# A change to a kernel

A Trainium2 kernel in Tile. Each change is traced through the code before it is run; then its result is given, and at the end why.

## The inputs

From the reference program:

~~~python
D_MODEL = 2048
BATCH = 1
SEQ = 1024
DEPTH = 1
CHUNK = 64
Q_BLOCK = 128
GROUP_W = 512
D_MIX = 4 * GROUP_W
EPS = 1e-6
NEG = -1e30
GMLP_BLOCK = 128
A_GROUPS = 4
A_GDIM = GROUP_W // A_GROUPS
B_HEADS = 8
B_HDIM = GROUP_W // B_HEADS
IDX_HEADS = 8
IDX_DIM = 64
TOPK_MAX = 256
T5_BUCKETS = 32
T5_MAX_DIST = 128
C_HEADS = 4
C_NOPE = 128
C_ROPE = 64
C_VDIM = GROUP_W // C_HEADS
C_QK = C_NOPE + C_ROPE
Q_LORA = 384
KV_LORA = 128
ROPE_BASE = 10000.0
D_HEADS = 8
D_HDIM = GROUP_W // D_HEADS
D_LEFT_CHUNKS = 8
D_BAND = (D_LEFT_CHUNKS + 1) * CHUNK
REL_CLIP = 128
IN_SIZES = (
    GROUP_W, GROUP_W, GROUP_W,
    GROUP_W, B_HDIM, B_HDIM, IDX_HEADS * IDX_DIM, IDX_DIM, IDX_HEADS, GROUP_W,
    Q_LORA, KV_LORA, C_ROPE, GROUP_W,
    GROUP_W, GROUP_W, GROUP_W, GROUP_W,
)
IN_COLS = sum(IN_SIZES)
kernel_name = "chunk_causal_hybrid_head_groups"
_first_inputs = setup_inputs
_narrow_inputs = setup_inputs
~~~

The reference program's inputs, by name, type and shape:

~~~text
x: float32 [1, 1024, 2048]
t5_bias: float32 [32, 8]
norm_g: float32 [1, 2048]
w_in: float32 [1, 2048, 6408]
a_v_gain: float32 [1, 512]
a_ws: float32 [1, 4, 128, 128]
a_bs: float32 [1, 4, 128]
b_q_gain: float32 [1, 64]
b_k_gain: float32 [1, 64]
c_qa_gain: float32 [1, 384]
c_kva_gain: float32 [1, 128]
c_w_qb: float32 [1, 384, 768]
c_w_kvb: float32 [1, 128, 1024]
c_q_gain: float32 [1, 192]
c_k_gain: float32 [1, 192]
d_q_gain: float32 [1, 64]
d_k_gain: float32 [1, 64]
d_rel_bias: float32 [1, 257, 8]
w_out: float32 [1, 2048, 2048]
~~~

## The kernel

This version passes the check below. Parts that the changes do not touch are left out, as marked.

~~~python
import math
from contextlib import ExitStack
import numpy as np
import concourse.bass as bass
import concourse.tile as tile
from concourse import mybir
F32 = mybir.dt.float32
F32R = mybir.dt.float32r
BF16 = mybir.dt.bfloat16
I32 = mybir.dt.int32
AF = mybir.ActivationFunctionType
ALU = mybir.AluOpType
AX = mybir.AxisListType
PSUM = bass.MemoryType.PSUM
P = 128
SEQ = 1024
DM = 2048
KT = DM // P
NB = SEQ // P
# ... lines 20 to 23 left out
A_U, A_V, A_Z = 0, 512, 1024
B_Q, B_K, B_IQ, B_IK, B_Z = 1536, 2048, 2176, 2688, 2760
C_Q, C_KR, C_Z = 3272, 3784, 3848
D_Q, D_K, D_V, D_Z = 4360, 4872, 5384, 5896
GA, GB, GC, GD = 0, 512, 1024, 1536
# ... lines 29 to 48 left out
class Driver:
    def __init__(self):
        self.t = 0.0
        self.threads = []
        self.busy = False
    def spawn(self, gen):
        th = [0.0, gen, None]
        self.threads.append(th)
        return th
# ... lines 58 to 73 left out
    def pump(self):
        if self.busy:
            return
        self.busy = True
        moved = True
        while moved:
            moved = False
            for th in list(self.threads):
                if self.ready(th):
                    if not self.step(th):
                        self.threads.remove(th)
                    moved = True
                    break
        self.busy = False
    def until(self, cond):
        while not cond():
            self.pump()
            if not cond():
                self.t += 0.2
    def window(self, gens, n):
        gens = iter(gens)
        active, more = [], True
        while True:
            while more and len(active) < n:
                g = next(gens, None)
                if g is None:
                    more = False
                else:
                    active.append([self.t, g, None])
            if not active:
                return
            hit = next((th for th in active if self.ready(th)), None)
            if hit is None:
# ... lines 107 to 110 left out
def build(tc, i, out, dbg=None):
    nc = tc.nc
    V, A, T, G, S = nc.vector, nc.scalar, nc.tensor, nc.gpsimd, nc.sync
    ctx = ExitStack()
    pool = lambda name, **kw: tc.tile_pool(name=name, bufs=kw.pop("bufs", 1), **kw)
    hi_prio = tc.high_priority
    drv = Driver()
    done = set()
    x_d, w_in, w_out = i["x"], i["w_in"], i["w_out"]
    dr = {}
# ... lines 121 to 127 stand in the diff
    qd_d = dram("qd_d", [SEQ, 512])
    kd_d = dram("kd_d", [SEQ, 512])
    vd_d = dram("vd_d", [SEQ, 512])
    cl_d = dram("cl_d", [SEQ, 512])
    qk_d = dram("qk_d", [SEQ, 8 * 192])
    vc_d = dram("vc_d", [SEQ, 512])
    av_d = dram("av_d", [SEQ, 512])
    kn_d = dram("kn_d", [SEQ, 64])
    bv_d = dram("bv_d", [SEQ, 64])
    kr_d = dram("kr_d", [SEQ, 64])
    t5_d = dram("t5_d", [8, 384])
    bd_d = dram("bd_d", [8, 384])
    t5_r = dram("t5_r", [8, P, 384])
    bd_r = dram("bd_r", [8, P, 384])
    pt_d = dram("pt_d", [SEQ, DM])
    tp = ctx.enter_context(pool("tp", side="right"))
    cp = ctx.enter_context(pool("cp"))
    sp = ctx.enter_context(pool("sp"))
    wp = ctx.enter_context(pool("wp"))
    pp = ctx.enter_context(pool("pp", space=PSUM))
    pa = ctx.enter_context(pool("pa", space=PSUM))
# ... lines 149 to 151 left out
    def abank(lat):
        while freed[0] > drv.t:
            yield freed[0] - drv.t
        freed.append(drv.t + lat)
        del freed[0]
        return bank()
    def obank():
        return pa.tile([P, 512], F32, tag="po", name="po", bufs=1)
# ... lines 160 to 162 left out
    def tok(ap, c0, n, m=None):
        v = ap.rearrange("(b p) c -> p b c", p=P)[:, :, c0:c0 + n]
        return v if m is None else v[:, 2 * m:2 * m + 2, :]
    def mm(o, l, r, start, stop):
        n = r.free_size()
        drv.t += n * 1.67e-3 if r.dtype == F32 else max(0.107, n * (0.42e-3 if n >= 256 else 1.67e-3))
        T.matmul(o, l, r, start=start, stop=stop, skip_group_check=True)
# ... lines 170 to 172 left out
    def rsqrt(dst, a, t, V=nc.vector):
# ... lines 174 to 184 left out
        V = eng or nc.vector
# ... lines 186 to 194 left out
        V.tensor_reduce(ss, sq, axis=AX.X, op=ALU.add)
        r = rms_scale(ss, m, d)
        V.tensor_tensor(dst, src, r.unsqueeze(2).to_broadcast([P, m, d]), op=ALU.mult)
        V.tensor_tensor(dst, dst, gain[:, None, :].to_broadcast([P, m, d]), op=ALU.mult)
    def split(hi, lo, src):
        A.copy(hi, src)
        V.tensor_tensor(lo, src, hi.bitcast(F32), op=ALU.subtract)
# ... lines 202 to 206 left out
    def split_half(hi, lo, ps, a=0):
# ... lines 208 to 214 left out
        for src, cname, dst, rows, at, o in jobs:
# ... lines 216 to 220 left out
        for src, cname, dst, rows, at, o in jobs:
# ... lines 222 to 228 left out
    def big(tag, name):
        return tp.tile([P, 4, 512], F32R, tag=tag, name=name, bufs=8)
    xh = [[big("th", "xh") for _ in range(2)] for _ in range(4)]
    xl = [[big("tl", "xl") for _ in range(2)] for _ in range(4)]
# ... lines 233 to 236 left out
    with pool("pr") as pr:
# ... lines 238 to 241 left out
        def load_sw(k):
            tag, n, ty = (("wr", 2, F32), ("wh", 3, F32R), ("wl", 3, F32R))[k // 2 % 3]
            raw = wp.tile([P, 2, 256], ty, tag=tag, name="sw", bufs=n).bitcast(F32)
            rows = w_in[k * P:(k + 2) * P]
# ... lines 246 to 248 left out
        def split_sw(k, raw):
            hi = swh[:, k:k + 2, 0:256]
# ... lines 251 to 253 left out
        def small(b, k0=0, k1=KT):
            if k0 == 0:
                banks[b] = pp.tile([P, 512], F32, tag="pp", name="pp", bufs=4)
            po = banks[b]
# ... lines 258 to 264 left out
        def load(b):
            xt = pr.tile([P, KT, P], F32, tag="xt", name="xt", bufs=3)
            for q in range(4):
                S.dma_start(xt[:, 4 * q:4 * q + 4],
                            x_d[b * P:(b + 1) * P, q * 512:(q + 1) * 512].rearrange("p (k c) -> p k c", k=4))
            return [xt[:, 4 * q:4 * q + 4] for q in range(4)]
# ... lines 271 to 277 left out
        def scale(x4, ss, s1, eng=G):
# ... lines 279 to 284 left out
        def flip(b, x4):
            for q in range(4):
# ... lines 287 to 289 left out
                bs = slice((b % 4) * P, (b % 4 + 1) * P)
                split(xh[q][b // 4][:, :, bs], xl[q][b // 4][:, :, bs], ps.rearrange("p (j c) -> p j c", j=4))
        xs = [load(0)]
        S.dma_start(gb, row_bc(i["norm_g"], DM).rearrange("p (k c) -> p k c", k=KT))
        xs.append(load(1))
        S.dma_start(iwr, w_in[:, B_IK + 64:B_IK + 72].rearrange("(k p) c -> p k c", p=P))
        raws = [load_sw(k) for k in range(0, 8, 2)]
        xs.append(load(2))
        raws += [load_sw(k) for k in range(8, KT, 2)]
# ... lines 299 to 301 left out
        scale(*n0, V)
        n1 = sums(xs[1])
        split(swh[:, :, 256:264], swl[:, :, 256:264], iwr)
        jobs = {0: [], 1: [(0, 0, 8), (1, 0, 8)], 2: [(0, 8, KT), (1, 8, KT)]}
        for b in range(NB):
            flip(b, xs[b])
            if b + 3 < NB:
                xs.append(load(b + 3))
            if b == 0:
                scale(*n1, V)
                for k in range(0, 8, 2):
                    split_sw(k, raws[k // 2])
            if b == 1:
                for k in range(8, KT, 2):
                    split_sw(k, raws[k // 2])
            if b + 2 < NB:
                scale(*sums(xs[b + 2]))
            for j in jobs.get(b, [(b - 1, 0, KT)]):
                small(*j)
        guard.__exit__(None, None, None)
        job = bias_tables(pr.tile([P, KT, P], F32, tag="xt", name="xt", bufs=3).rearrange("p k c -> p (k c)"))
        next(job)
# ... lines 324 to 330 stand in the diff
        G.memset(m, 0.0)
        G.memset(m[rows, c0:c0 + 64], NEG)
        return m
    def gain_tile(pl, src, d, name, scale=None, off=0):
        t = pl.tile([P, d], F32, name=name)
        S.dma_start(t, row_bc(src, d, off))
        if scale is not None:
            V.tensor_scalar(t, t, scale, None, op0=ALU.mult)
# ... lines 339 to 342 left out
    def load_w(k, c0):
        early = c0 == B_IQ and k < 4
        with (ExitStack() if early else hi_prio()):
            raw = wp.tile([P, 2, 256], F32, tag="wr", name="wr", bufs=2)
            S.dma_start(raw, w_in[k * P:(k + 2) * P, c0:c0 + 256].rearrange("(k p) c -> p k c", p=P))
            hi = wp.tile([P, 2, 256], F32R, tag="wh", name="wh", bufs=3)
            lo = wp.tile([P, 2, 256], F32R, tag="wl", name="wl", bufs=3)
            A.copy(hi, raw)
            G.tensor_tensor(lo, raw, hi.bitcast(F32), op=ALU.subtract)
        return hi, lo
    def banks4():
        return [pp.tile([P, 512], F32, tag="pp", name="pp", bufs=4) for _ in range(4)]
    def project(c0, evac):
        pss = banks4()
        for k in range(0, KT, 2):
            wh, wl = load_w(k, c0)
            turns = [(kq, b) for kq in range(2) for b in range(NB)]
            if k in (0, KT - 2):
                turns.sort(key=lambda v: (v[1] // 2, v[0], v[1]))
            for kq, b in turns:
                kk = k + kq
                o = pss[b // 2][:, (b % 2) * 256:(b % 2) * 256 + 256]
                h, l = xtok(xh, kk, b), xtok(xl, kk, b)
                mm(o, h, wh[:, kq], kk == 0 and b % 2 == 0, False)
                mm(o, h, wl[:, kq], False, False)
                mm(o, l, wh[:, kq], False, kk == KT - 1 and b % 2 == 1)
                if b % 2:
                    drv.pump()
        for m in range(4):
            evac(m, pss[m].rearrange("p (b c) -> p b c", b=2))
    def project_t(c0, evac, before=None):
        pss = banks4()
        for k in range(0, KT, 2):
            wh, wl = load_w(k, c0)
            turns = [(kq, j, hf) for kq in range(2) for j in range(2) for hf in range(2)]
            if k in (0, KT - 2):
                turns.sort(key=lambda v: (v[1], v[2], v[0]))
            for kq, j, hf in turns:
                kk = k + kq
                o = pss[2 * j + hf]
                cs = slice(j * P, (j + 1) * P)
                h, l = xh[kk // 4][hf][:, kk % 4], xl[kk // 4][hf][:, kk % 4]
                mm(o, wh[:, kq, cs], h, kk == 0, False)
                mm(o, wh[:, kq, cs], l, False, False)
                mm(o, wl[:, kq, cs], h, False, kk == KT - 1)
                drv.pump()
        if before is not None:
            before()
        for j in range(2):
            for hf in range(2):
                evac(j, hf, pss[2 * j + hf])
    def htile():
        return hp.tile([P, 512], F32, tag="hs", name="hs", bufs=5)
    def ttile():
        return hp.tile([P, 512], F32, tag="ht", name="ht", bufs=1)
    pair = lambda t: t.rearrange("p (b c) -> p b c", b=2)
    def stage(m, ps):
        h = pair(htile())
# ... lines 401 to 416 stand in the diff
                h = stage(m, ps)
                if gain is not None:
                    q = pair(ttile())
                    f = lambda t: t.rearrange("p b (h d) -> p (b h) d", d=64)
                    norm_heads(f(h), f(h), f(q), 8, 64, gain)
                S.dma_start(tok(dst, 256 * c, 256, m), h)
            project(c0 + 256 * c, evac)
    def duo(pl, src, c0, n, bufs=1):
        t = pl.tile([P, NB, P], F32, tag="duo", name="duo", bufs=bufs)[:, :, 0:n]
        S.dma_start(t, tok(src, c0, n))
        return t
    def turn(t, f, lat=2.6):
        for hf in range(2):
            ps = yield from abank(lat)
            for j in range(4):
                v = t[:, 4 * hf + j]
                tr(ps[:v.shape[-1], j * P:(j + 1) * P], v)
            f(slice(512 * hf, 512 * hf + 512), ps)
    def softmax(sS, s_lo, pieces, score, add):
        mx = sp.tile([P, 4], F32, tag="mx", name="mx", bufs=6)
        nm = sp.tile([P, 2], F32, tag="nm", name="nm", bufs=6)
        for n, (s0, w) in enumerate(pieces):
            ps = yield from abank(1.4 + 1.1e-3 * w)
            score(ps[:, :w], s0, w)
            V.tensor_tensor_reduce(sS[:, s0 - s_lo:s0 - s_lo + w], ps[:, :w], add(s0, w), 1.0, LOW,
# ... lines 442 to 445 left out
        A.activation(sS[:, :tot], sS[:, :tot], AF.Exp, bias=nm[:, 0:1], accum_out=den[:, 0:1])
        V.reciprocal(den[:, 1:2], den[:, 0:1])
        G.tensor_scalar(sS[:, :tot], sS[:, :tot], den[:, 1:2], 0.5, op0=ALU.mult, op1=ALU.mult)
    def cut(w):
        return [w] if w <= 512 else [(w // 2 + 127) // P * P, w - (w // 2 + 127) // P * P]
    def runs(s0, end, near):
        out_ = []
        if end - near > s0:
            for w in cut(end - near - s0):
                out_.append((s0, w))
# ... lines 456 to 460 left out
        g = pl.tile([P, 256], F32, tag="gs", name="gs", bufs=2)
# ... lines 462 to 468 left out
    def flow(pl, idx, groups, vs, state, fresh):
        yield lambda: state["turned"] == idx
        n, pend = 0, []
        while n < len(groups) or pend:
            if n < len(groups) and state["pend"] < 2:
                part = list(groups[n:n + 2])
                if len(part) == 2 and (part[0][1][1] is None or part[1][1][0] is None):
                    part.reverse()
                ps = yield from abank(2.6)
                ph = pl.tile([P, 512], F32R, tag="ph", name="ph", bufs=2)
                plo = pl.tile([P, 512], F32R, tag="pl", name="pl", bufs=2)
                full = []
                for a, (s, ins, c0) in enumerate(part):
                    for slot, src in enumerate(ins):
                        c = 256 * a + P * slot
                        if src is None:
                            for t in (ph, plo):
                                G.memset(t[:, c:c + P].bitcast(F32), 0.0)
                        else:
                            tr(ps[:, c:c + P], src)
                            full.append(c)
                cs = slice(full[0], full[-1] + P)
                split(ph[:, cs], plo[:, cs], ps[:, cs])
                state["pend"] += 1
                last = max(drv.t + 2.2, pend[-1][0] + 0.9 if pend else 0.0)
                pend.append((last, part, ph, plo))
                n += 2
                if n >= len(groups):
# ... lines 497 to 502 left out
            at, part, ph, plo = pend.pop(0)
            if fresh:
                at = max(at, state["free"])
            if at > drv.t:
                yield at - drv.t
            if fresh:
                state["po"], state["first"], fresh = obank(), True, False
            for a, (s, ins, c0) in enumerate(part):
                o = state["po"][:, c0:c0 + 256]
                mm(o, vs[:, s], ph[:, 256 * a:256 * a + 256], state["first"], False)
# ... lines 513 to 522 stand in the diff
    score = ip.tile([P, SOFF[NB]], F32, name="score")
    ik = ikpool.__enter__()
    ikh = ik.tile([P, SEQ], F32R, name="ikh")
    ikl = ik.tile([P, SEQ], F32R, name="ikl")
    with pool("ik") as kp:
        V.tensor_scalar(iw, so[:, :, 256:264], float(8 ** -0.5) * 0.125, None, op0=ALU.mult)
        for _ in turn(so[:, :, 128:192], lambda s, ps: split_half(ikh[:, s], ikl[:, s], ps)):
            pass
# ... lines 531 to 533 left out
        kq = kp.tile([P, NB, 64], F32, name="kq")
        norm_heads(kn, so[:, :, 0:64], kq, NB, 64, bk_gain)
# ... lines 536 to 539 left out
    for src, dst in ((t5_d, t5_r), (bd_d, bd_r)):
        S.dma_start(dst, bass.AP(src.tensor, src.offset, [[384, 8], [0, P], [1, 384]]))
    iqp = iqpool.__enter__()
    iq_tiles = {}
    def project_iq():
        for c in range(2):
            def evac(j, hf, ps):
                if j == hf == 0:
                    drv.until(lambda: c == 0 or "idx0" in done)
                    for hh in range(4):
                        iq_tiles[4 * c + hh] = iqp.tile([P, SEQ], F32R, tag="iqs", name="iqs", bufs=4)
                s = slice(512 * hf, 512 * hf + 512)
                a, b_ = iq_tiles[4 * c + 2 * j], iq_tiles[4 * c + 2 * j + 1]
                with hi_prio():
                    split(a[0:64, s], a[64:128, s], ps[0:64])
                    split(b_[64:128, s], b_[0:64, s], ps[64:128])
            project_t(B_IQ + 256 * c, evac)
            done.add(("iq", c))
    def index_thread():
        for c in range(2):
            yield lambda: ("iq", c) in done
            yield 3.0
            for b in range(2, NB):
                for hh in range(4):
                    hd = 4 * c + hh
                    s0 = 0
# ... lines 566 to 579 left out
    def topk(ip, maskb):
# ... lines 581 to 585 left out
        R = ip.tile([P, nq], I32, name="R")
        cand = ip.tile([P, nq], I32, name="cand")
        need = ip.tile([P, nq], F32, name="need")
        t1 = ip.tile([P, SEQ], BF16, name="t1")
# ... lines 590 to 592 left out
        def count(b, th, op, other=False):
# ... lines 594 to 603 left out
        V.tensor_scalar(mi, cnt, TOPK, None, op0=ALU.is_lt)
# ... lines 605 to 615 left out
        for b in range(2, NB):
            n = P * (b + 1)
            th = R.bitcast(F32)[:, b - 2:b - 1]
# ... lines 619 to 621 left out
            V.tensor_scalar(e1[:, :n], sc, th, None, op0=ALU.is_equal)
            V.tensor_tensor_scan(cum[:, :n], e1[:, :n], e1[:, :n], 0.0, op0=ALU.add, op1=ALU.max)
            V.scalar_tensor_tensor(e1[:, :n], cum[:, :n], need[:, b - 2:b - 1], e1[:, :n], op0=ALU.is_le, op1=ALU.mult)
            V.tensor_tensor(t1[:, :n], t1[:, :n], e1[:, :n], op=ALU.add)
            V.tensor_scalar(maskb[:, SOFF[b]:SOFF[b] + n], t1[:, :n], -NEG, NEG, op0=ALU.mult, op1=ALU.add)
            yield 5.0
    def b_attention(ap, maskb):
        kkh = ap.tile([P, SEQ], F32R, name="kkh")
        kkl = ap.tile([P, SEQ], F32R, name="kkl")
# ... lines 631 to 635 left out
        state = {"n": 0, "scored": 0, "turned": 0, "pend": 0, "free": 0.0}
        def unit(idx, hp_, b):
            yield lambda: hp_ in heads and state["scored"] == idx and state["turned"] >= idx - 1
            gs, qs = heads[hp_]
# ... lines 640 to 642 left out
            for a in range(2):
                sS.append(ap.tile([P, SEQ], F32, tag="sS", name="sS", bufs=4))
                if b >= 2:
                    gm = ap.tile([P, 256], F32, tag="gm", name="gm", bufs=2)
                    G.tensor_tensor(gm, gs[a], maskb[:, SOFF[b + 1] - 256:SOFF[b + 1]], op=ALU.add)
                else:
                    gm = gs[a]
                def score_(ps, s0, w):
                    q = qs[a][:, b * P:(b + 1) * P]
                    mm(ps, q, kkh[:, s0:s0 + w], True, False)
                    mm(ps, q, kkl[:, s0:s0 + w], False, True)
                def add_(s0, w):
                    return gm[:, 256 - w:] if s0 + w == W else maskb[:, SOFF[b] + s0:SOFF[b] + s0 + w]
                yield from softmax(sS[a], 0, runs(0, W, near), score_, add_)
            state["scored"] += 1
            yield 3.3 + 3.4 * W / 1024
            groups = [(s, [t[:, s * P:(s + 1) * P] for t in sS], 256 * (b % 2)) for s in range(b + 1)]
            yield from flow(ap, idx, groups, vs, state, b % 2 == 0)
# ... lines 661 to 667 stand in the diff
                f = lambda v, a: v.rearrange("p (b h c) -> p b h c", b=2, h=2)[:, :, a]
                with hi_prio():
                    A.copy(t, po[64:128])
# ... lines 671 to 677 stand in the diff
        def setup(hp_):
            nat = duo(ap, qb_d, P * hp_, P)
            gs = [skew(ap, t5_r, 2 * hp_ + a) for a in range(2)]
            yield 3.5 if hp_ else 10.0
            yield lambda: state["scored"] >= 8 * hp_
            qs = [ap.tile([P, SEQ], F32R, tag="qs", name="qs", bufs=2) for _ in range(2)]
            yield from turn(nat, lambda s, ps: stack2(qs[0][:, s], qs[1][:, s], ps), 4.0)
            yield 2.0
            heads[hp_] = (gs, qs)
# ... lines 687 to 692 left out
        yield from drv.window(units, 4)
    def d_attention(ap):
        state = {"n": 0, "scored": 0, "turned": 0, "pend": 0, "free": 0.0}
        cm = edge_mask(ap, 384, slice(64, 128), 0)
        heads, vals = {}, {}
        def unit(idx, h, m):
# ... lines 699 to 702 left out
            for b in blocks:
                t = ap.tile([P, 640], F32, tag="sS", name="sS", bufs=4)
                lo, end = P * max(0, b - 4), P * (b + 1)
                near = min(end, 256)
                def score_(ps, s0, w):
                    q = qs[:, b * P:(b + 1) * P]
                    mm(ps, q, kh[:, s0:s0 + w], True, False)
                    mm(ps, q, kl[:, s0:s0 + w], False, True)
                def add_(s0, w):
                    if s0 + w == end:
                        return g[:, 256 - w:]
                    return cm[:, 0:w] if b >= 4 else cm[:, 64:64 + w]
                yield from softmax(t, lo, runs(lo, end, near), score_, add_)
                sS.append(t)
                lows.append(lo // P)
            state["scored"] += 1
            yield 4.8
            groups = []
            for s in range(lows[0], blocks[1] + 1):
                ins = [t[:, (s - lo) * P:(s - lo + 1) * P] if lo <= s <= b else None
                       for t, lo, b in zip(sS, lows, blocks)]
                groups.append((s, ins, 256 * (m % 2)))
            yield lambda: h in vals
            yield from flow(ap, idx, groups, vals[h], state, m % 2 == 0)
            if m % 2:
# ... lines 728 to 742 stand in the diff
            nat = duo(ap, kd_d, P * hp_, P)
            yield 3.5
            yield lambda: state["scored"] >= 8 * hp_
            gs = [skew(ap, bd_r, 2 * hp_ + a) for a in range(2)]
            kh = [ap.tile([P, SEQ], F32R, tag="kh", name="kh", bufs=2) for _ in range(2)]
            kl = [ap.tile([P, SEQ], F32R, tag="kl", name="kl", bufs=2) for _ in range(2)]
            def halves(s, ps):
                for a in range(2):
# ... lines 751 to 756 left out
            qs = [ap.tile([P, SEQ], F32R, tag="qs", name="qs", bufs=2) for _ in range(2)]
# ... lines 758 to 760 left out
            for a in range(2):
                heads[2 * hp_ + a] = (gs[a], kh[a], kl[a], qs[a])
# ... lines 763 to 771 left out
        yield from drv.window(units, 4)
    def lora():
        with pool("lw") as lp, ExitStack() as lctx:
# ... lines 775 to 787 left out
            with pool("lr") as lr:
                for k in range(4):
                    raw = lr.tile([P, 1024], F32, tag="lraw", name="lraw", bufs=2)
# ... lines 791 to 801 left out
            def pre(b):
                yield lambda: len(got) + 2 > b
                rows = slice(b * P, (b + 1) * P)
# ... lines 805 to 823 left out
            def main(b):
# ... lines 825 to 827 left out
                rows = slice(b * P, (b + 1) * P)
                ch, cl = ready[b]
                qk = lp.tile([P, 8, 192], F32, tag="qk", name="qk", bufs=2)
                S.dma_start(qk[:, 4, 128:192], kr_d[rows])
                vs = lp.tile([P, 4, P], F32, tag="vs", name="vs", bufs=1)
                for n in range(2):
                    ps = yield from abank(6.0)
                    cs = slice(384 * n, 384 * n + 384)
# ... lines 836 to 840 left out
                for n in range(2):
                    ps = yield from abank(5.0)
                    cs = slice(512 * n, 512 * n + 512)
# ... lines 844 to 866 left out
                t1, t2, t3 = (f[:, 256 * n:256 * n + 256].rearrange("p (h d) -> p h d", d=32) for n in range(3))
                t4 = lp.tile([P, 256], F32, tag="t4", name="t4", bufs=1).rearrange("p (h d) -> p h d", d=32)
# ... lines 869 to 879 left out
    def c_attention(ap):
        state = {"n": 0, "scored": 0, "turned": 0, "pend": 0, "free": 0.0}
# ... lines 882 to 888 left out
        def unit(idx, h, b):
# ... lines 890 to 893 left out
            def score_(ps, s0, w):
# ... lines 895 to 899 left out
                mm(ps, qrs[:, qsl], krl[:, ksl], False, True)
            def add_(s0, w):
                return cm[:, 576 - w:576] if s0 + w == W else cm[:, 0:w]
# ... lines 903 to 907 left out
            while t0 <= b or pend:
                if t0 <= b and state["pend"] < 2:
# ... lines 910 to 914 left out
                    A.copy(pT[:, :tn * P], ps[:, :tn * P])
                    state["pend"] += 1
                    pend.append((drv.t + 1.4, t0, tn, pT))
# ... lines 918 to 925 left out
                at, t1, tn, pT = pend.pop(0)
                if fresh:
                    at = max(at, state["free"])
                if at > drv.t:
                    yield at - drv.t
                if fresh:
                    state["po"], state["first"], fresh = obank(), True, False
                for j in range(tn):
                    mm(state["po"][:, (b % 4) * P:(b % 4 + 1) * P], v[:, t1 + j], pT[:, j * P:(j + 1) * P],
                       state["first"], False)
                    state["first"] = False
                state["pend"] -= 1
# ... lines 938 to 946 stand in the diff
        def setup(h):
            t = nat(192 * h)
            yield 3.5 if h else 13.0
            yield lambda: state["scored"] >= 8 * h
            qnh, qnl, qrs = big1("qnh"), big1("qnl"), big1("qrs")
            yield from turn(t[:, :, 0:128], lambda s, ps: split(qnh[:, s], qnl[:, s], ps))
            yield from turn(t[:, :, 128:192], lambda s, ps: stack(qrs[:, s], ps))
            t = nat(768 + 192 * h)
# ... lines 955 to 958 left out
            yield from turn(t[:, :, 0:128], lambda s, ps: split(knh[:, s], knl[:, s], ps))
# ... lines 960 to 970 left out
        yield from drv.window(units, 4)
    def a_mix(ap):
# ... lines 973 to 980 left out
        ps = yield from abank(1.6)
        for g in range(4):
            tr(ps[:, g * P:(g + 1) * P], ws[:, g])
        A.copy(wT, ps.rearrange("p (g i) -> p g i", g=4))
        G.memset(wT[64:128, :, 0:64], 0.0)
        grp = ug_d.rearrange("(g p) t -> p g t", p=P)
        def unit(b):
            rows = slice(b * P, (b + 1) * P)
# ... lines 989 to 999 left out
            for g in range(4):
                mm(ps[:, g * P:(g + 1) * P], vt[:, g * P:(g + 1) * P], wT[:, g], g == 0, g == 3)
# ... lines 1002 to 1004 left out
            S.dma_start(grp[:, :, rows], f(t))
        yield from drv.window([unit(b) for b in range(NB)], 3)
    def mixers():
# ... lines 1008 to 1010 left out
        mpool = pool("mk", side="right")
# ... lines 1012 to 1015 left out
        yield lambda: "bq" in done
# ... lines 1017 to 1019 left out
        done.add("yb")
        yield lambda: "cq" in done
        yield from lora()
        yield lambda: "dz" in done
        yield 14.0
        with pool("da") as ap:
            yield from d_attention(ap)
        done.add("yd")
        yield lambda: "cz" in done
        with pool("ca") as ap:
            yield from c_attention(ap)
        done.add("yc")
        yield lambda: "au" in done
        with pool("aa") as ap:
# ... lines 1034 to 1055 stand in the diff
        project(C_Q + 256 * c, evac)
# ... lines 1057 to 1111 stand in the diff
                    split_y(kt, S2, a11)
                    split_y(kt, S1, a22)
# ... lines 1114 to 1130 stand in the diff
        S.dma_start(t, w_out[r0:r0 + 256, c0:c0 + 512].rearrange("(k p) c -> p k c", p=P))
        return t[:, :, 0:256], t[:, :, 256:512]
    def split_w(src):
        hi = wp.tile([P, 2, 256], F32R, tag="wh", name="wh", bufs=3)
        lo = wp.tile([P, 2, 256], F32R, tag="wl", name="wl", bufs=3)
        A.copy(hi, src)
        G.tensor_tensor(lo, src, hi.bitcast(F32), op=ALU.subtract)
        return hi, lo
    def product(pss, at, ws, start):
        for h in range(2):
            wh, wl = ws[h]
            turns = [(kq, j) for kq in range(2) for j in range(4)]
            if h == 1:
                turns.sort(key=lambda v: (v[1] // 2, v[0], v[1]))
            for kq, j in turns:
                yh, yl = (t[:, at[1], j * P:(j + 1) * P] for t in slots[2 * h + kq][at[0]])
                o = pss[j // 2][:, 256 * (j % 2):256 * (j % 2) + 256]
                mm(o, yh, wh[:, kq], start and h == kq == 0 and j % 2 == 0, False)
                mm(o, yh, wl[:, kq], False, False)
                mm(o, yl, wh[:, kq], False, False)
    def rows_of(t, jp):
        return slice(512 * t + 256 * jp, 512 * t + 256 * jp + 256)
    def out_unit(g1, g2, c0, src, dst, rp, last):
        cs = slice(c0, c0 + 512)
        ks1 = [load_wo(g1, h, c0) for h in range(2)]
        ks2 = [load_wo(g2, h, c0) for h in range(2)]
        res = {}
        for jp in range(2):
            for t in range(2):
                res[t, jp] = rp.tile([P, 2, 512], F32, tag="xr", name="xr", bufs=4)
                S.dma_start(res[t, jp], src[rows_of(t, jp), cs].rearrange("(j p) c -> p j c", p=P))
        ws = {}
        with hi_prio():
            ws["b11"] = [split_w(b11) for b11, _ in ks1]
            t2 = []
            for (b11, b12), (_, b22) in zip(ks1, ks2):
                t2.append(op.tile([P, 2, 256], F32, tag="t2", name="t2", bufs=2))
                V.tensor_tensor(b11, b12, b11, op=ALU.subtract)
                V.tensor_tensor(t2[-1], b22, b11, op=ALU.subtract)
            ws["t2"] = [split_w(t) for t in t2]
            ws["t1"] = [split_w(b11) for b11, _ in ks1]
            ws["b21"] = [split_w(b21) for b21, _ in ks2]
            for (_, b12), (_, b22) in zip(ks1, ks2):
                V.tensor_tensor(b12, b22, b12, op=ALU.subtract)
            ws["t3"] = [split_w(b12) for _, b12 in ks1]
            for (b21, _), t in zip(ks2, t2):
                V.tensor_tensor(b21, b21, t, op=ALU.subtract)
            ws["t4"] = [split_w(b21) for b21, _ in ks2]
            ws["b22"] = [split_w(b22) for _, b22 in ks2]
# ... lines 1180 to 1182 left out
        def add(t, n, pss):
            for jp in range(2):
                o = res[t, jp][:, :, 256 * n:256 * n + 256]
                V.tensor_tensor(o, o, f(pss[jp]), op=ALU.add)
        product(X, A11, ws["b11"], True)
        for jp in range(2):
            p1 = rp.tile([P, 512], F32, tag="p1", name="p1", bufs=2)
            A.copy(p1, X[jp])
            for t, n in ((0, 1), (1, 1), (1, 0)):
                o = res[t, jp][:, :, 256 * n:256 * n + 256]
                V.tensor_tensor(o, o, f(p1), op=ALU.add)
        product(Y, S2, ws["t2"], True)
        add(0, 1, Y)
        product(Z, S1, ws["t1"], True)
        add(1, 1, Z)
        product(X, A12, ws["b21"], False)
        add(0, 0, X)
        product(Y, S3, ws["t3"], False)
        add(1, 1, Y)
        add(1, 0, Y)
        product(W, A22, ws["t4"], True)
        add(1, 0, W)
        product(Z, S4, ws["b22"], False)
        def store(t, jp, n0, n1):
            cs = slice(c0 + 256 * n0, c0 + 256 * n1)
            S.dma_start(dst[rows_of(t, jp), cs].rearrange("(j p) c -> p j c", p=P),
                        res[t, jp][:, :, 256 * n0:256 * n1])
        for jp in range(2):
            store(1, jp, 0, 2)
        if last:
            for jp in range(2):
                store(0, jp, 0, 1)
        add(0, 1, Z)
        for jp in range(2):
# ... lines 1217 to 1225 stand in the diff
            out_unit(g1, g2, 512 * c, x_d if n == 0 else pt_d, pt_d if n == 0 else out, rp, n == 1 and c == 3)
    if dbg is not None:
        for k, v in dbg.items():
            S.dma_start(v, dr[k])
    ctx.close()
_SHAPES = {
    "x": (1024, 2048), "t5_bias": (32, 8), "norm_g": (1, 2048), "w_in": (2048, 6408), "a_v_gain": (1, 512),
    "a_ws": (4, 128, 128), "a_bs": (4, 128), "b_q_gain": (1, 64), "b_k_gain": (1, 64), "c_qa_gain": (1, 384),
# ... lines 1234 to 1240 left out
def kernel(**inputs):
# ... lines 1242 to 1246 left out
    given.update(shape_constants())
# ... lines 1248 to 1250 left out
    out = nc.dram_tensor("out_0", (SEQ, DM), F32, kind="ExternalOutput").ap()
    trace(nc, aps, out)
    r = run_bass_kernel_spmd(nc, [arrays], core_ids=[0])
    return r.results[0]["out_0"].reshape(1, SEQ, DM)
~~~

## The check

Each version is built for the chip and then run in the instruction-level simulator with its race detector on. The run must end, and the outputs must be finite and agree with the reference within bounds. A version can fail by a data race, a semaphore race, a deadlock, NaN or inf, wrong values, a read of memory that it has not written, or a refusal by the build. The simulator fills memory that was never written with NaN and refuses most reads of bytes that still belong to an earlier tile. Tile gives a tile its slot at its first write; tiles of one tag take their slots in the order in which the code first writes them, while other ready work may be reordered; a deadlock over slots is found when the kernel is built.

## Change 1, to the kernel above

~~~diff
--- before.py
+++ after.py
@@ -121,7 +121,8 @@
     def dram(name, shape):
         dr[name] = tc.dram_tile(shape, F32, name=name)
         return dr[name]
-    sz_d = dram("sz_d", [2048, SEQ])
+    xt_d = dram("xt_d", [2048, SEQ])
+    ct_d = dram("ct_d", [2560, SEQ])
     y_d = dram("y_d", [2048, SEQ])
     ug_d = dram("ug_d", [512, SEQ])
     qb_d = dram("qb_d", [SEQ, 512])
@@ -324,7 +325,7 @@
         next(job)
         small(NB - 1)
     cp = ctx.enter_context(pool("cq"))
-    hctx, yctx = ExitStack(), ExitStack()
+    hctx = ExitStack()
     hp = hctx.enter_context(pool("hp"))
     def edge_mask(pl, n, rows, c0):
         m = pl.tile([P, n], F32, name="em")
@@ -401,16 +402,6 @@
         with hi_prio():
             A.copy(h, ps)
         return h
-    def project_gate(c0, g0):
-        for c in range(2):
-            def evac(j, hf, ps):
-                h = htile()
-                with hi_prio():
-                    A.activation(h, ps, AF.Tanh, scale=0.5)
-                    V.scalar_tensor_tensor(h, h, 1.0, ps, op0=ALU.add, op1=ALU.mult)
-                r0 = g0 + 256 * c + P * j
-                S.dma_start(sz_d[r0:r0 + P, 512 * hf:512 * hf + 512], h)
-            project_t(c0 + 256 * c, evac)
     def project_heads(c0, dst, gain):
         for c in range(2):
             def evac(m, ps):
@@ -513,10 +504,6 @@
                 state["first"] = False
                 mm(o, vs[:, s], plo[:, 256 * a:256 * a + 256], False, False)
             state["pend"] -= 1
-    def gate(pl, row, c0, n):
-        z = pl.tile([P, n], F32, tag="z", name="z", bufs=1)
-        S.dma_start(z, sz_d[row:row + P, c0:c0 + n])
-        return z
     SOFF = {b: sum(P * (c + 1) for c in range(2, b)) for b in range(2, NB + 1)}
     ipool, ikpool, iqpool = pool("ip"), pool("ikk"), pool("iq")
     ip = ipool.__enter__()
@@ -661,7 +648,6 @@
             if b % 2:
                 po = state["po"]
                 row = GB + P * hp_
-                z = gate(ap, row, P * (b - 1), 256)
                 t = ap.tile([P, 512], F32, tag="yt", name="yt", bufs=1)[0:64]
                 y = ap.tile([P, 256], F32, tag="y", name="y", bufs=1)
                 state["free"] = drv.t + 2.8
@@ -671,7 +657,6 @@
                     for a in range(2):
                         V.tensor_tensor(y[64 * a:64 * a + 64].rearrange("p (b c) -> p b c", b=2),
                                         f(po[0:64], a), f(t, a), op=ALU.add)
-                V.tensor_tensor(y, y, z, op=ALU.mult)
                 S.dma_start(y_d[row:row + P, P * (b - 1):P * (b + 1)], y)
             state["n"] += 1
         heads = {}
@@ -728,15 +713,12 @@
                 po = state["po"]
                 r0, c0 = 64 * (h % 2), 512 * (m // 2)
                 row = GD + 64 * h
-                z = ap.tile([P, 512], F32, tag="z", name="z", bufs=1)
-                S.dma_start(z[r0:r0 + 64], sz_d[row:row + 64, c0:c0 + 512])
                 t = ap.tile([P, 512], F32, tag="yt", name="yt", bufs=1)[0:64]
                 y = ap.tile([P, 512], F32, tag="y", name="y", bufs=1)
                 state["free"] = drv.t + 2.8
                 with hi_prio():
                     A.copy(t, po[64:128])
                     V.tensor_tensor(y[r0:r0 + 64], po[0:64], t, op=ALU.add)
-                V.tensor_tensor(y[r0:r0 + 64], y[r0:r0 + 64], z[r0:r0 + 64], op=ALU.mult)
                 S.dma_start(y_d[row:row + 64, c0:c0 + 512], y[r0:r0 + 64])
             state["n"] += 1
         def setup(hp_):
@@ -938,9 +920,9 @@
             if b % 4 == 3:
                 state["free"] = drv.t + 1.6
                 row, c0 = GC + P * h, P * (b - 3)
-                z = gate(ap, row, c0, 512)
                 y = ap.tile([P, 512], F32, tag="y", name="y", bufs=1)
-                V.tensor_tensor(y, state["po"], z, op=ALU.mult)
+                with hi_prio():
+                    A.copy(y, state["po"])
                 S.dma_start(y_d[row:row + P, c0:c0 + 512], y)
             state["n"] += 1
         heads = {}
@@ -1034,22 +1016,33 @@
             yield from a_mix(ap)
         done.add("am")
     drv.spawn(mixers())
-    def gelu2(ps, r):
-        t, h = r(ttile()), r(htile())
-        with hi_prio():
-            A.copy(h, ps)
+    def gelu2(ps, r, h=None):
+        t = r(ttile())
+        if h is None:
+            h = r(htile())
+            with hi_prio():
+                A.copy(h, ps)
         A.activation(t, h, AF.Square)
         V.tensor_scalar(t, t, 0.044715, 1.0, op0=ALU.mult, op1=ALU.add)
         V.tensor_tensor(t, t, h, op=ALU.mult)
         A.activation(t, t, AF.Tanh, scale=math.sqrt(2.0 / math.pi))
         V.scalar_tensor_tensor(h, t, 1.0, h, op0=ALU.add, op1=ALU.mult)
         return h
+    def store_x():
+        yield 30.0
+        for kk in range(KT):
+            for hf in range(2):
+                t = htile()
+                G.tensor_tensor(t, xh[kk // 4][hf][:, kk % 4].bitcast(F32), xl[kk // 4][hf][:, kk % 4].bitcast(F32),
+                                op=ALU.add)
+                S.dma_start(xt_d[kk * P:(kk + 1) * P, 512 * hf:512 * hf + 512], t)
+                yield 9.0
+        done.add("xt")
+    drv.spawn(store_x())
     project_iq()
     project_heads(B_Q, qb_d, bq_gain)
-    project_gate(B_Z, GB)
     done.add("bq")
     project_heads(D_V, vd_d, None)
-    project_gate(D_Z, GD)
     for c in range(2):
         def evac(m, ps):
             S.dma_start(tok(cl_d, 256 * c, 256, m), stage(m, ps))
@@ -1057,55 +1050,25 @@
     done.add("cq")
     project_heads(D_K, kd_d, dk_gain)
     project_heads(D_Q, qd_d, dq_gain)
-    done.add("dz")
-    project_gate(C_Z, GC)
-    done.add("cz")
+    done.update(("dz", "cz"))
+    drv.until(lambda: "xt" in done)
     for c in range(2):
         def evac(m, ps):
             S.dma_start(tok(av_d, 256 * c, 256, m), gelu2(ps, pair))
         project(A_V + 256 * c, evac)
-    for c in range(2):
-        def evac(j, hf, ps):
-            r0 = 256 * c + P * j
-            S.dma_start(ug_d[r0:r0 + P, 512 * hf:512 * hf + 512], gelu2(ps, lambda t: t))
-        project_t(A_U + 256 * c, evac)
-    done.add("au")
-    yp = None
-    for c in range(2):
-        def evac(j, hf, ps):
-            r0, cs = 256 * c + P * j, slice(512 * hf, 512 * hf + 512)
-            t = yp.tile([P, 512], F32, tag="ug", name="ug", bufs=4)
-            S.dma_start(t, ug_d[r0:r0 + P, cs])
-            h = htile()
-            with hi_prio():
-                A.activation(h, ps, AF.Tanh, scale=0.5)
-                V.scalar_tensor_tensor(h, h, 1.0, ps, op0=ALU.add, op1=ALU.mult)
-                V.tensor_tensor(h, h, t, op=ALU.mult)
-            S.dma_start(y_d[GA + r0:GA + r0 + P, cs], h)
-        def before():
-            nonlocal yp
-            if yp is None:
-                drv.until(lambda: "am" in done and not drv.threads)
-                yp = yctx.enter_context(pool("yp"))
-        project_t(A_Z + 256 * c, evac, before)
     A11, S2, S1, A12, S3, A22, S4 = (0, 0), (0, 1), (0, 2), (0, 3), (1, 0), (1, 1), (1, 2)
-    op = ctx.enter_context(pool("op", side="right"))
     slots = {}
     def split_y(kt, at, src):
         hi, lo = (t[:, at[1]] for t in slots[kt][at[0]])
         split(hi, lo, src)
-    def load_y(g, kt):
-        t = op.tile([P, SEQ], F32, tag="ys", name="ys", bufs=3)
-        S.dma_start(t, y_d[512 * g + P * kt:512 * g + P * (kt + 1)])
-        return t
-    def prepare(g1, g2, part):
+    def prepare(load, part):
         for kt in range(4):
             slots.setdefault(kt, {})[part] = (big("th", "yh"), big("tl", "yl"))
         with hi_prio():
             if part == 0:
                 for kt in range(4):
-                    q, r = load_y(g1, kt), load_y(g2, kt)
-                    a11, a21, a12, a22 = q[:, 0:512], q[:, 512:1024], r[:, 0:512], r[:, 512:1024]
+                    a11, a21 = load(0, kt)
+                    a12, a22 = load(1, kt)
                     split_y(kt, A11, a11)
                     V.tensor_tensor(a22, a21, a22, op=ALU.add)
                     V.tensor_tensor(a11, a22, a11, op=ALU.subtract)
@@ -1114,17 +1077,140 @@
                     split_y(kt, A12, a12)
                 return
             for kt in range(4):
-                q = load_y(g1, kt)
-                V.tensor_tensor(q[:, 0:512], q[:, 0:512], q[:, 512:1024], op=ALU.subtract)
-                split_y(kt, S3, q[:, 0:512])
+                a11, a21 = load(0, kt)
+                V.tensor_tensor(a11, a11, a21, op=ALU.subtract)
+                split_y(kt, S3, a11)
             for kt in range(4):
-                r = load_y(g2, kt)
-                a12, a22 = r[:, 0:512], r[:, 512:1024]
+                a12, a22 = load(1, kt)
                 split_y(kt, A22, a22)
                 V.tensor_tensor(a12, a12, a22, op=ALU.subtract)
                 for t in slots[kt][1]:
                     V.tensor_tensor(a12, a12, t[:, S3[1]].bitcast(F32), op=ALU.add)
                 split_y(kt, S4, a12)
+    def load_x(chunk):
+        def load(k, kt):
+            r0 = 1024 * chunk + 512 * k + P * kt
+            ts = htile(), htile()
+            for hf, t in enumerate(ts):
+                S.dma_start(t, xt_d[r0:r0 + P, 512 * hf:512 * hf + 512])
+            return ts
+        return load
+    def split_t(src):
+        hi, lo = (wp.tile([P, 4, P], F32R, tag=tag, name=tag, bufs=3) for tag in ("wh", "wl"))
+        A.copy(hi, src)
+        G.tensor_tensor(lo, src, hi.bitcast(F32), op=ALU.subtract)
+        return hi, lo
+    def half_unit(chunk, c0, row, raw, acc, evac):
+        k1, k2 = (raw[:, 2 * k:2 * k + 2].rearrange("p a c -> p (a c)").rearrange("p (k c) -> p k c", k=4)
+                  for k in range(2))
+        with hi_prio():
+            for k, t in ((0, k1), (1, k2)):
+                r0 = 1024 * chunk + 512 * k
+                S.dma_start(t, w_in[r0:r0 + 512, c0:c0 + 256].rearrange("(k p) c -> p k c", p=P))
+            b11, b12, b21, b22 = k1[:, :, 0:P], k1[:, :, P:256], k2[:, :, 0:P], k2[:, :, P:256]
+            t2 = wp.tile([P, 512], F32, tag="wr", name="t2", bufs=2).rearrange("p (k c) -> p k c", k=4)
+            w = {"b11": split_t(b11)}
+            V.tensor_tensor(b11, b12, b11, op=ALU.subtract)
+            V.tensor_tensor(t2, b22, b11, op=ALU.subtract)
+            w["t2"] = split_t(t2)
+            w["t1"] = split_t(b11)
+            w["b21"] = split_t(b21)
+            V.tensor_tensor(b12, b22, b12, op=ALU.subtract)
+            w["t3"] = split_t(b12)
+            V.tensor_tensor(b21, b21, t2, op=ALU.subtract)
+            w["t4"] = split_t(b21)
+            w["b22"] = split_t(b22)
+        rows = [slice(row + P * n, row + P * n + P) for n in range(2)]
+        if chunk:
+            for t in range(2):
+                for n in range(2):
+                    S.dma_start(acc[:, 2 * t + n], ct_d[rows[n], 512 * t:512 * t + 512])
+        a, b, c, d = banks4()
+        c11, c12, c21, c22 = (acc[:, n] for n in range(4))
+        def product(o, at, wn, start):
+            wh, wl = w[wn]
+            for kt in range(4):
+                h, l = (t[:, at[1]] for t in slots[kt][at[0]])
+                mm(o, wh[:, kt], h, start and kt == 0, False)
+                mm(o, wh[:, kt], l, False, False)
+                mm(o, wl[:, kt], h, False, False)
+                drv.pump()
+        def add(o, x, ps):
+            with hi_prio():
+                V.tensor_tensor(o, x, ps, op=ALU.add)
+        product(a, A11, "b11", True)
+        p1 = wp.tile([P, 512], F32, tag="wr", name="p1", bufs=2)
+        with hi_prio():
+            A.copy(p1, a)
+            if chunk:
+                for o in (c12, c22, c21):
+                    G.tensor_tensor(o, o, p1, op=ALU.add)
+        base = (lambda o: o) if chunk else (lambda o: p1)
+        product(c, S2, "t2", True)
+        add(c12, base(c12), c)
+        product(b, S1, "t1", True)
+        add(c22, base(c22), b)
+        product(a, A12, "b21", False)
+        if chunk:
+            add(c11, c11, a)
+        else:
+            with hi_prio():
+                A.copy(c11, a)
+        product(c, S3, "t3", False)
+        add(c22, c22, c)
+        add(c21, base(c21), c)
+        product(d, A22, "t4", True)
+        add(c21, c21, d)
+        product(b, S4, "b22", False)
+        add(c12, c12, b)
+        for n, t in ((0, 0), (1, 1), (0, 1), (1, 0)):
+            o, ts = acc[:, 2 * t + n], slice(512 * t, 512 * t + 512)
+            if chunk:
+                evac(o, P * n, ts)
+            else:
+                S.dma_start(ct_d[rows[n], ts], o)
+    def gate_with(src, s0, y0):
+        def evac(o, r0, ts):
+            y, h = htile(), htile()
+            S.dma_start(y, src[s0 + r0:s0 + r0 + P, ts])
+            A.activation(h, o, AF.Tanh, scale=0.5)
+            V.scalar_tensor_tensor(h, h, 1.0, o, op0=ALU.add, op1=ALU.mult)
+            V.tensor_tensor(h, h, y, op=ALU.mult)
+            S.dma_start(y_d[y0 + r0:y0 + r0 + P, ts], h)
+        return evac
+    def gelu_u(u0):
+        def evac(o, r0, ts):
+            S.dma_start(ug_d[u0 + r0:u0 + r0 + P, ts], gelu2(None, lambda t: t, o))
+        return evac
+    groups = []
+    for c in range(2):
+        groups.append((A_U + 256 * c, gelu_u(256 * c), "av"))
+    for c0, g0, need in ((B_Z, GB, "yb"), (D_Z, GD, "yd"), (C_Z, GC, "yc")):
+        for c in range(2):
+            groups.append((c0 + 256 * c, gate_with(y_d, g0 + 256 * c, g0 + 256 * c), need))
+    for c in range(2):
+        groups.append((A_Z + 256 * c, gate_with(ug_d, 256 * c, GA + 256 * c), "am"))
+    done.add("av")
+    for chunk in range(2):
+        for part in range(2):
+            prepare(load_x(chunk), part)
+        if chunk == 0:
+            raw = tp.tile([P, 4, 512], F32, tag="tl", name="raw", bufs=8)
+            acc = tp.tile([P, 4, 512], F32, tag="th", name="acc", bufs=8)
+        for n, (c0, evac, need) in enumerate(groups):
+            if chunk:
+                drv.until(lambda: need in done)
+            half_unit(chunk, c0, 256 * n, raw, acc, evac)
+            if chunk and n == 1:
+                done.add("au")
+    drv.until(lambda: not drv.threads)
+    op = ctx.enter_context(pool("op", side="right"))
+    def load_y(gs):
+        def load(k, kt):
+            t = op.tile([P, SEQ], F32, tag="ys", name="ys", bufs=3)
+            S.dma_start(t, y_d[512 * gs[k] + P * kt:512 * gs[k] + P * (kt + 1)])
+            return t[:, 0:512], t[:, 512:1024]
+        return load
     def load_wo(g, h, c0):
         t = op.tile([P, 2, 512], F32, tag="wo", name="wo", bufs=6)
         r0 = 512 * g + 256 * h
@@ -1217,9 +1303,8 @@
             store(0, jp, int(last), 2)
     for n, (g1, g2) in enumerate(((1, 3), (2, 0))):
         for part in range(2):
-            prepare(g1, g2, part)
+            prepare(load_y((g1, g2)), part)
         if n == 0:
-            yctx.close()
             hctx.close()
             rp = ctx.enter_context(pool("rp"))
         for c in range(4):
~~~

### Trace

1. The diff, in its order.
- `sz_d` is removed; `xt_d` [2048, SEQ] and `ct_d` [2560, SEQ] are added in DRAM.
- `yctx` is dropped.
- `project_gate` and `gate` are removed; the z tiles leave the b and d units, and `c_attention` now copies `state["po"]` to `y` on Scalar.
- `gelu2` gains an optional `h`.
- Thread `store_x` uses `htile()` (tag hs, 5 slots) and reads xh and xl.
- The gate projections and the A_U and A_Z projections leave the main sequence; `drv.until("xt" in done)` precedes A_V.
- `prepare` takes a loader; `load_x` uses hs tiles.
- `split_t` and `half_unit` use tags wh, wl and wr of `wp`, and four pp banks.
- `raw` (tag tl) and `acc` (tag th) are new tiles of `tp`.
- `groups` lists ten units, run for two chunks; `op` opens later and `load_y` is rewritten.

2. Removed waits. Did any mixer depend on the gates? `yield lambda: "dz" in done` and the "cz" one are now met by `done.update(("dz", "cz"))`, after D_K and D_Q have been projected. The line "bq" comes after `project_heads(B_Q, ...)`. The z loads are gone together with `sz_d`, and no printed line still names `sz_d`. Units with need "yb", "yd" or "yc" wait for those names before the evac reads `y_d`. "au" is set after n == 1 of chunk 1, and the only later need that relies on it is "am" at n = 8 and n = 9. No circular wait arises in the generator driver.

3. `store_x`. Who writes `xt_d` before `load_x` reads it? Each of 16 kk times 2 hf stores a [128, 512] piece, kk = 0 hf = 0 at rows 0:128 columns 0:512, and the last at rows 1920:2048 columns 512:1024. That is the full 2048 x 1024. "xt" is added after the 32nd, and `drv.until` precedes the A_V projection. The add on GpSimd has two SBUF inputs and an SBUF output at partition 0, so PSUM is not involved. The reads of xh are emitted before any `big` call of `prepare`, and so precede the reuse of those slots. `hi + lo` restores the scaled x. This place closes.

4. hs slots in `prepare(load_x(0), 0)`. For kt = 0, `load(0, kt)` takes two htiles and `load(1, kt)` two more: four live of five. Nothing in the kt body calls `drv.pump()`, and the splits and adds of kt = 0 need no further hs tile. kt = 1 then reuses released slots. Part 1 has two live at a time. No lock there.

5. wh and wl in `half_unit`. The split order is b11, t2, t1, b21, t3, t4, b22. The product order is b11, t2, t1, b21, t3, t4, b22. With 3 slots, t4 or b22 wait only for earlier products, and the order matches. A [P,4,P] F32R tile is 2048 bytes, the same as [P,2,256]. For wr: t2 is read by its split and by the b21 subtraction, and p1 by the adds. Two slots suffice.

6. The th and tl tags. How many tiles of each are live when `raw` and `acc` are first written? `big` uses `bufs=8`. The startup lines make 4 x 2 = 8 xh tiles and 8 xl tiles, all of the slots. Then for chunk 0:
- `prepare(load, 0)` runs `slots.setdefault(kt, {})[part] = (big("th", "yh"), big("tl", "yl"))` for kt 0..3: 4 th and 4 tl.
- `prepare(load, 1)` does so again: 4 th and 4 tl.

The total is 8 yh and 8 yl. They take over every slot of xh and xl. The xh and xl readers have all been emitted earlier (projections and `store_x`), so that takeover is possible.

7. Next come `raw = tp.tile([P, 4, 512], F32, tag="tl", name="raw", bufs=8)` and `acc` with tag th. Each is the ninth live tile of its tag. Does one of the eight end before `raw` is written? `raw` is first written by the two `S.dma_start(t, w_in[...])` at the start of the first `half_unit`. The yl tiles are read in `product` by `h, l = (t[:, at[1]] for t in slots[kt][at[0]])`. A11, S2, S1 and A12 read part 0 for kt 0..3; S3, A22 and S4 read part 1 for kt 0..3. So all eight yl tiles are read in this same unit, and again in each of the other nine units of chunk 0. None has its last reader before the tenth unit.

8. Could the scheduler move those readers ahead of the write to `raw`? The first one is `product(a, A11, "b11", True)`, whose stationary operand is `split_t(b11)`, and `b11 = k1[:, :, 0:P]` is a view of `raw`. Every later weight derives from `raw` too. The cycle is therefore: the DMA into `raw` waits for a tl slot; the slot waits for the release of a yl tile; that release waits for matmuls of the first to tenth units; those wait for weights from `raw`. Reordering of ready work cannot open it, since none of that work is ready.

9. Does the correction hold if slot matching depends on the tile's name or dtype? The tag is given explicitly as "tl", and the other names xl and yl share it already. Part 1 leaves its fourth quarter (index 3) unused, but that is within a tile and gives no slot. Nor does the driver's time model matter, for the slots are in `tp`, and the mixers' printed tiles are in other pools.

10. `acc` by itself meets the same condition. Its first write in chunk 0 is `add(c12, base(c12), c)`, before S3, A22 and S4 of that unit and before nine whole units that read the yh tiles. It too would stay without a slot.

11. Remaining places, briefly. `product(a, A12, "b21", False)` adds on the A11 sum in its own bank, as intended, since p1 is copied first. For chunk 0, c12 = p1 + c, c22 = p1 + b, then plus c after S3, and c21 = p1 + c + d; the sums follow the scheme of `out_unit`. The rows of `ct_d` for n = 9 end at 2304 + 256 = 2560, within bounds. In `gate_with`, `y_d` rows are read and rewritten at the same place, which is a tracked dependency of the DRAM tile. The `y` copy in `c_attention` is Scalar reading PSUM into SBUF, which is legal. SBUF grows by no printed tile, for raw and acc claim existing tags. Lines left out bear on none of the cycle in step 8.

12. Weighing. The only fault found is the ninth tile in an eight-slot tag, and it holds on every schedule, before anything runs in the simulator. The forecast is a deadlock over slots, reported while the kernel is built, with the DMA into `raw` waiting for a yl tile that the products needing `raw` keep alive.

Verdict before the run: it deadlocks (chance of passing: 4 in 100).

### Result

The version deadlocked.

~~~text
DeadlockException: Deadlock detected!
Tile qk_11997 (needed by I-11998, InstDMACopy from kernel.py::813) is waiting for a slot of tag 'qk' (without tag= or offset=, a tile's tag is its name) of pool 'lp' (bufs=2); all of that tag's slots are held by qk_11350, qk_11775.
Tile raw_11610 (needed by I-11612, InstDMACopy from kernel.py::1109) is waiting for a slot of tag 'tl' of pool 'tp' (bufs=8); all of that tag's slots are held by yl_11451, yl_11453, yl_11455, yl_11457, yl_11531, yl_11533, yl_11535, yl_11537.
Tile hs_15449 (needed by I-15451, InstDMACopy from kernel.py::1095) is waiting for a slot of tag 'hs' (without tag= or offset=, a tile's tag is its name) of pool 'hp' (bufs=5); all of that tag's slots are held by hs_15427, hs_15431, hs_15432, hs_15445, hs_15446.
If the tiles on a line above must be live at the same time, raise bufs= for their tag or give some of them another tag.
  line 1337, in kernel: trace(nc, aps, out)
  line 1323, in trace: with tile.TileContext(nc, schedule_with_timeline_sim=True) as tc:
~~~

## Trying a fix

Steps 6 to 8 found the fault: raw_11610, the ninth tile of tag `tl` (bufs=8), waits at line 1109 behind eight yl tiles whose readers need `raw`. Step 10's `acc` is mended alike. hs_15449 follows from stalled splits; qk_11997 likely does. The unused index 3 of the part 1 tiles supplies both.

~~~diff
--- before.py
+++ after.py
@@ -1102,11 +1102,9 @@
         return hi, lo
     def half_unit(chunk, c0, row, raw, acc, evac):
-        k1, k2 = (raw[:, 2 * k:2 * k + 2].rearrange("p a c -> p (a c)").rearrange("p (k c) -> p k c", k=4)
-                  for k in range(2))
+        b11, b12, b21, b22 = (r.rearrange("p (k c) -> p k c", k=4) for r in raw)
         with hi_prio():
-            for k, t in ((0, k1), (1, k2)):
-                r0 = 1024 * chunk + 512 * k
-                S.dma_start(t, w_in[r0:r0 + 512, c0:c0 + 256].rearrange("(k p) c -> p k c", p=P))
-            b11, b12, b21, b22 = k1[:, :, 0:P], k1[:, :, P:256], k2[:, :, 0:P], k2[:, :, P:256]
+            for q, t in enumerate((b11, b12, b21, b22)):
+                r0, cw = 1024 * chunk + 512 * (q // 2), c0 + P * (q % 2)
+                S.dma_start(t, w_in[r0:r0 + 512, cw:cw + P].rearrange("(k p) c -> p k c", p=P))
             t2 = wp.tile([P, 512], F32, tag="wr", name="t2", bufs=2).rearrange("p (k c) -> p k c", k=4)
             w = {"b11": split_t(b11)}
@@ -1125,7 +1123,7 @@
             for t in range(2):
                 for n in range(2):
-                    S.dma_start(acc[:, 2 * t + n], ct_d[rows[n], 512 * t:512 * t + 512])
+                    S.dma_start(acc[2 * t + n], ct_d[rows[n], 512 * t:512 * t + 512])
         a, b, c, d = banks4()
-        c11, c12, c21, c22 = (acc[:, n] for n in range(4))
+        c11, c12, c21, c22 = acc
         def product(o, at, wn, start):
             wh, wl = w[wn]
@@ -1165,5 +1163,5 @@
         add(c12, c12, b)
         for n, t in ((0, 0), (1, 1), (0, 1), (1, 0)):
-            o, ts = acc[:, 2 * t + n], slice(512 * t, 512 * t + 512)
+            o, ts = acc[2 * t + n], slice(512 * t, 512 * t + 512)
             if chunk:
                 evac(o, P * n, ts)
@@ -1195,7 +1193,5 @@
         for part in range(2):
             prepare(load_x(chunk), part)
-        if chunk == 0:
-            raw = tp.tile([P, 4, 512], F32, tag="tl", name="raw", bufs=8)
-            acc = tp.tile([P, 4, 512], F32, tag="th", name="acc", bufs=8)
+        acc, raw = ([slots[kt][1][v][:, 3].bitcast(F32) for kt in range(4)] for v in range(2))
         for n, (c0, evac, need) in enumerate(groups):
             if chunk:
~~~

Only eight tiles remain in each tag. `raw` and `acc` take the four spare 512-column quarters of the part 1 yl and yh tiles, renewed for each chunk, and each weight block of 4 x 128 columns fills one quarter. SBUF does not grow. The risks are the qk_11997 line, which may hide a second fault in left-out `lora` lines, and F32 writes beside F32R data. The first weighs more, yet a pass is likelier. Chance of passing: 72 in 100.

The patched version was refused by the build.

~~~text
DOES NOT COMPILE: [INTERNAL_ERROR] [NCC_INLA001] Unhandled exception with message: === BIR verification failed ===
Reason: Instruction output is consumed by FP32r matmult I-11766 but is not rounded to FP32r
Instruction: I-11765
Opcode: TensorCopy
Instruction Source: (TensorCopy: I-11765)Source Kernel "kernel:"File "kernel.py",line 1156
Output index: 0
Argument AP:
Access Pattern: [[2048,128],[1,512]]
Offset: 1536
Memory Location: {yh_11530}@SB<0,147424>(128x8192)#Internal DebugInfo: <yh_11530||[128, 4, 512]>
[cut]
~~~

### A second try, on top of the first

The first fault is gone: the version was scheduled and no deadlock is reported. The first patch fell short by its placement. It put F32 sums into index 3 of a tile whose other quarters are matmul operands. The message, cut at its end, names TensorCopy I-11765 writing yh_11530 at offset 1536 = 3 x 512; that is `A.copy(c11, a)`, an F32 output. FP32r matmul I-11766 reads the same memory location, and the build wants its writers rounded. The DMAs into the yl quarters are the same slip. A repair needs F32 tiles of their own within eight slots. Part 1 holds 3 x 4 = 12 quarters, which fill three tiles when one tile serves S3, one A22 and one S4, with `kt` as the quarter. Then 4 + 3 + 1 = 8 for each tag.

~~~diff
--- before.py
+++ after.py
@@ -1059,10 +1059,13 @@
     A11, S2, S1, A12, S3, A22, S4 = (0, 0), (0, 1), (0, 2), (0, 3), (1, 0), (1, 1), (1, 2)
     slots = {}
+    def quarters(kt, at):
+        ts, n = (slots[4 + at[1]], kt) if at[0] else (slots[kt], at[1])
+        return [t[:, n] for t in ts]
     def split_y(kt, at, src):
-        hi, lo = (t[:, at[1]] for t in slots[kt][at[0]])
+        hi, lo = quarters(kt, at)
         split(hi, lo, src)
     def prepare(load, part):
-        for kt in range(4):
-            slots.setdefault(kt, {})[part] = (big("th", "yh"), big("tl", "yl"))
+        for n in range(4, 7) if part else range(4):
+            slots[n] = (big("th", "yh"), big("tl", "yl"))
         with hi_prio():
             if part == 0:
@@ -1085,6 +1088,6 @@
                 split_y(kt, A22, a22)
                 V.tensor_tensor(a12, a12, a22, op=ALU.subtract)
-                for t in slots[kt][1]:
-                    V.tensor_tensor(a12, a12, t[:, S3[1]].bitcast(F32), op=ALU.add)
+                for t in quarters(kt, S3):
+                    V.tensor_tensor(a12, a12, t.bitcast(F32), op=ALU.add)
                 split_y(kt, S4, a12)
     def load_x(chunk):
@@ -1129,5 +1132,5 @@
             wh, wl = w[wn]
             for kt in range(4):
-                h, l = (t[:, at[1]] for t in slots[kt][at[0]])
+                h, l = quarters(kt, at)
                 mm(o, wh[:, kt], h, start and kt == 0, False)
                 mm(o, wh[:, kt], l, False, False)
@@ -1193,5 +1196,8 @@
         for part in range(2):
             prepare(load_x(chunk), part)
-        acc, raw = ([slots[kt][1][v][:, 3].bitcast(F32) for kt in range(4)] for v in range(2))
+        if chunk == 0:
+            raw_t = tp.tile([P, 4, 512], F32, tag="tl", name="raw", bufs=8)
+            acc_t = tp.tile([P, 4, 512], F32, tag="th", name="acc", bufs=8)
+            raw, acc = ([t[:, n] for n in range(4)] for t in (raw_t, acc_t))
         for n, (c0, evac, need) in enumerate(groups):
             if chunk:
@@ -1226,5 +1232,5 @@
                 turns.sort(key=lambda v: (v[1] // 2, v[0], v[1]))
             for kq, j in turns:
-                yh, yl = (t[:, at[1], j * P:(j + 1) * P] for t in slots[2 * h + kq][at[0]])
+                yh, yl = (t[:, j * P:(j + 1) * P] for t in quarters(2 * h + kq, at))
                 o = pss[j // 2][:, 256 * (j % 2):256 * (j % 2) + 256]
                 mm(o, yh, wh[:, kq], start and h == kq == 0 and j % 2 == 0, False)
~~~

Each tag now has seven operand tiles and one F32 tile, so the eight slots suffice, and no F32 write shares a tile with an FP32r operand. All four printed readers of `slots` go through `quarters`. The new tiles of chunk 1 wait only for products of chunk 0, which closes no cycle. SBUF is unchanged. The risk left is a race or a wrong value that no run has yet reached, since both earlier versions stopped in the build. Chance of passing: 82 in 100.

The patched version passed the check.

The pass confirms the count 7 + 1 in each tag. `hs` at five slots and `qk` at two needed no change. The patch cures the fault, adds no order beyond need and gives up no part of the change; the patched version was not run on a chip.

The second try reads its message too widely. `G.memset(t[:, c:c + P].bitcast(F32), 0.0)` writes F32 zeros into matmul operands in versions that built, and no message named the DMAs.

## Why change 1 failed

The rule that decides the case is stated in the check and in the message: a tile gets its slot at its first write, and the tiles of one tag that must live together may not exceed `bufs`. Before the change, `th` and `tl` held only the operands, eight at a time, and the raw weights of `load_w` came through `wr` in `wp`, so no reader of a full tag waited for a ninth tile in it.

The first try's build showed a second rule. A TensorCopy whose output is F32 may not write a tile that an FP32r matmul reads, even in a quarter that no product uses: the build connected the two through the tile. Before the change, the `th` and `tl` tiles were written through `split`, whose outputs are F32R. Spare bytes inside an operand tile are therefore no place for such F32 copies, and the second try freed whole tiles.

On a chip. The build stops while the instructions are being ordered, so no program exists and nothing reaches a chip.

The trace in hindsight. The forecast was right, by the true cause. Steps 6 to 8 decided it and hold. Step 10's count for `acc` holds by the same arithmetic, though no message names `th`.

Step 4 took `hs` alone and found no lock, which the patched version bears out with five slots. The trace did not mention that chunk 1 would overfill the tags again, with eight new pairs beside the same `raw` and `acc`, nor the `qk` wait. The `hs` and `qk` waits went away with the shortage in `th` and `tl`; how `qk` hung on it rests on left-out lines. Step 9 noted the unused fourth quarter and rightly said that it gives no slot; packing part 1 into three tiles does. Step 11 leaves out the last term of `c12`, which `add(c12, c12, b)` adds; the code has it, and the forecast did not rest on it.

To carry over. When a change places a new long-lived tile in an existing tag, count every tile of that tag still read after the new tile's first write, and check whether those reads need data from the new tile. Count also the tiles of that tag that are first written while the new tile is still in use. An unused quarter inside each tile frees no slot, and a quarter of an FP32r operand tile is no safe home for F32 results. Pack the operands into fewer tiles, raise `bufs`, or use another tag if the memory allows it.
